# A change to a kernel

A Trainium2 kernel in Tile. Each change is traced through the code before it is run; then its result is given, and at the end why.

## The inputs

From the reference program:

~~~python
D_MODEL = 2048
BATCH = 1
SEQ = 512
DEPTH = 1
DEC_BATCH = 8
DEC_SEQ = 1
PAST_LEN = 4096
PAGE_SIZE = 128
N_META = 16
HEAD_DIM = 64
ATTN_WIDTH = D_MODEL // 2
N_HEADS = ATTN_WIDTH // HEAD_DIM
N_KV_HEADS = N_HEADS // 4
GQA_GROUP = N_HEADS // N_KV_HEADS
WINDOW = 128
BLOCK = 128
ROT_DIM = HEAD_DIM // 4
ROPE_THETA = 500000.0
POOL_WIDTH = D_MODEL - ATTN_WIDTH
POOL_WINDOWS = (2, 4, 8, 16)
N_POOL_GROUPS = len(POOL_WINDOWS)
POOL_GROUP_WIDTH = POOL_WIDTH // N_POOL_GROUPS
POOL_HIST = max(POOL_WINDOWS) - 1
Q_COLS = N_HEADS * HEAD_DIM
KV_COLS = N_KV_HEADS * HEAD_DIM
IN_COLS = Q_COLS + 2 * KV_COLS + POOL_WIDTH
D_FF = ((-(-8 * D_MODEL // 3)) + 255) // 256 * 256
DEEPNORM_ALPHA = (2.0 * DEPTH) ** 0.25
DEEPNORM_BETA = (8.0 * DEPTH) ** -0.25
LN_EPS = 1e-5
NEG_INF = -1e30
kernel_name = "hymba_swa_sink_multiscale_pool_deepnorm_step"
_drawn_inputs = setup_inputs
def setup_inputs(seed: int = 0) -> dict:
    key = jax.random.key(seed)
    ks = jax.random.split(key, 24)
    f32 = jnp.float32
    nrm = lambda k, shape, s: jax.random.normal(k, shape, f32) * s
    w_keep = min(WINDOW, PAST_LEN)
    return {
        "x_prompt": nrm(ks[0], (BATCH, SEQ, D_MODEL), 1.0),
        "x_sample": nrm(ks[1], (DEC_BATCH, DEC_SEQ, D_MODEL), 1.0),
        "cache_k": nrm(ks[2], (DEPTH, DEC_BATCH, w_keep, N_KV_HEADS, HEAD_DIM), 1.0),
        "cache_v": nrm(ks[3], (DEPTH, DEC_BATCH, w_keep, N_KV_HEADS, HEAD_DIM), 1.0),
        "state_pool": nrm(ks[4], (DEPTH, DEC_BATCH, POOL_HIST, POOL_WIDTH), 1.0),
        "meta_tokens": nrm(ks[5], (N_META, D_MODEL), 1.0),
        "ln_in_g": 1.0 + nrm(ks[6], (D_MODEL,), 0.02),
        "ln_in_b": nrm(ks[7], (D_MODEL,), 0.02),
        "w_in": nrm(ks[8], (DEPTH, D_MODEL, IN_COLS), D_MODEL ** -0.5),
        "b_in": nrm(ks[9], (DEPTH, IN_COLS), 0.02),
        "attn_sinks": nrm(ks[10], (DEPTH, N_HEADS), 1.0),
        "w_pool": nrm(ks[11], (DEPTH, N_POOL_GROUPS, POOL_GROUP_WIDTH, POOL_GROUP_WIDTH), POOL_GROUP_WIDTH ** -0.5),
        "pool_scale": 1.0 + nrm(ks[12], (DEPTH, POOL_WIDTH), 0.1),
        "w_o": nrm(ks[13], (DEPTH, D_MODEL, D_MODEL), D_MODEL ** -0.5 * DEEPNORM_BETA),
        "ln1_g": 1.0 + nrm(ks[14], (DEPTH, D_MODEL), 0.02),
        "ln1_b": nrm(ks[15], (DEPTH, D_MODEL), 0.02),
        "w_gate": nrm(ks[16], (DEPTH, D_MODEL, D_FF), D_MODEL ** -0.5),
        "w_up": nrm(ks[17], (DEPTH, D_MODEL, D_FF), D_MODEL ** -0.5),
        "w_down": nrm(ks[18], (DEPTH, D_FF, D_MODEL), D_FF ** -0.5 * DEEPNORM_BETA),
        "ln2_g": 1.0 + nrm(ks[19], (DEPTH, D_MODEL), 0.02),
        "ln2_b": nrm(ks[20], (DEPTH, D_MODEL), 0.02),
    }
def setup_inputs(seed=0):
    import zlib
    import numpy as np
    out = dict(_drawn_inputs(seed))
    spreads = {}
    factors = {'ln_in_g': 2.668,
     'ln_in_b': 2.691,
     'b_in': 7.407,
     'attn_sinks': 8.0,
     'ln1_g': 2.672,
     'ln2_g': 8.497,
     'ln2_b': 8.366,
     'ln1_b': 6.041}
    for name, (base, spread) in spreads.items():
        noise = np.random.default_rng([zlib.crc32(name.encode()), seed]).standard_normal(out[name].shape)
        drawn = base * np.exp(spread * noise) if base else spread * noise
        out[name] = __import__('jax').numpy.asarray(drawn.astype(out[name].dtype))
    for name, factor in factors.items():
        out[name] = (out[name] * factor).astype(out[name].dtype)
    return out
~~~

## The kernel

This version passes the check below. Parts that the changes do not touch are left out, as marked.

~~~python
from contextlib import ExitStack, contextmanager, nullcontext
from itertools import chain
import concourse.bass as bass
import concourse.tile as tile
from concourse import mybir
from concourse._compat import with_exitstack
F32 = mybir.dt.float32
F32R = mybir.dt.float32r
AF = mybir.ActivationFunctionType
ALU = mybir.AluOpType
AX = mybir.AxisListType
P = 128
# ... lines 13 to 16 left out
NS = 8
# ... lines 18 to 27 left out
F_TILES = 44
NPAIR = F_TILES // 2
CH = 11
NCH = F_TILES // CH
# ... lines 32 to 59 left out
def hybrid_step(ctx, tc, xin, w_in, w_o, w_g, w_u, w_d, w_pool, par_d, cst_d, ident_d, ln2gb, kct_d, vc_d, hist_d,
# ... lines 61 to 131 left out
    def step(*engines):
        block = nc.cur_bb.bb
        last = block.instructions[-1]
        yield
        code = block.instructions
        start = next(k for k in reversed(range(len(code))) if code[k] is last) + 1
        new = {}
        for i in code[start:]:
            if i.engine in [e.engine for e in engines]:
                new.setdefault(i.engine, []).append(i)
                for j in behind.get(i.engine, ()):
                    tc.add_manual_dep(i, j, mybir.DependencyInfo(mybir.DependencyClass.NoSync,
                                                                 mybir.DependencyReason.DATA), reason="step")
        behind.update({e: [i.name for i in v][-12:] for e, v in new.items()})
# ... lines 146 to 168 left out
    def full_block(src, name, out, hi, lo, low=None, apart=False, side=None, between=None):
        def mm(w, g, js):
            for kk in range(4):
# ... lines 172 to 175 left out
                if side is not None:
                    next(side)
        js = list(range(len(out)))
        ws = []
        for h in range(2):
            raw = load_raw(src[:, h * 1024:(h + 1) * 1024], f"{name}_{h}")
            for g in range(2):
                with step(nc.scalar, nc.vector) if between else nullcontext():
# ... lines 184 to 211 left out
    with ExitStack() as sa:
# ... lines 213 to 362 left out
        for h in range(2):
            for g in range(4):
# ... lines 365 to 385 left out
                if n < 4:
                    with step(*three):
                        for _ in range((1, 2, 1)[g]):
                            next(later.pop(0))
# ... lines 390 to 591 left out
        def sample_attention():
# ... lines 593 to 604 left out
            prod = pa.tile([P, 8, NS], F32, tag="smp", name="prod")
            nc.vector.tensor_add(prod, qd[:, 0], qd[:, 1])
            for i in range(2):
                ts = slice(4 * i, 4 * i + 4)
                nc.vector.tensor_mul(prod[:, ts, :], prod[:, ts, :], kT[:, i:i + 1, C_S:C_P].to_broadcast([P, 4, NS]))
# ... lines 610 to 613 left out
            nc.tensor.matmul(sp[:64, 256:258], prod.rearrange("p t b -> p (t b)"), cst[:, CIND:CIND + 2],
# ... lines 615 to 659 left out
        def block(n):
            with step(pe):
                if n[0] == "q":
                    qs[int(n[1])] = q_block(int(n[1]))
                else:
                    us.append(u_block(int(n[1]), n == "u7", sample if n == "u6" else None))
                    next(us[-1])
# ... lines 667 to 670 left out
        for t in range(8):
            with step(pe):
# ... lines 673 to 675 left out
                if t >= 6:
                    next(sample)
# ... lines 678 to 681 left out
            if t == 6:
                next(sample)
            with step(pe):
                if t < 7:
                    att_turn(t)
                for u in done:
                    next(u)
                if t == 6:
                    next(sample)
            if t in (3, 5, 6):
                with step(pe):
                    next(pool_group((t - 2) // 2))
            for name in names[1:]:
                block(name)
        with step(pe):
            att_turn(7)
            next(sample)
        g3 = pool_group(3, True)
        for p in range(2):
            with step(pe):
                next(g3)
                next(us[0])
                if p == 0:
                    att_values(7)
                    next(sample)
# ... lines 707 to 755 left out
    def out_proj(h, side=None):
        zs = pb.tile([P, HN], F32, tag="zs", bufs=2)
        for m in range(KT):
# ... lines 759 to 786 left out
            if side is not None:
                next(side, None)
# ... lines 789 to 883 left out
    class Set:
        def __init__(self, w, i, name):
            self.w, self.i, self.name = w, i, name
            self.raw, self.bk, self.p1, self.s3, self.next, self.made = {}, {}, None, False, None, {}
# ... lines 888 to 907 left out
        def prod(self, n, bk, first=True, halves=(0, 1)):
            b = {1: "b11", 2: "b21", 3: "b22", 4: "t4", 5: "t1", 6: "t2", 7: "t3"}[n]
            src = self.source(n)
            for g in halves:
                wh, wl = split(src[:, g * 512:(g + 1) * 512], f"{self.name}_{n}{g}")
                if g == 0 and n == 1:
                    self.early()
                if g == 0 and n == 3 and self.next and (self.next.p1 is not None or self.next.bk):
                    self.next.early()
                for kk in range(4):
                    k = 4 * g + kk
                    sl = slice(kk * P, (kk + 1) * P)
                    hi, lo = bop[b][k // 2]
                    products([bk], wh[:, sl], wl[:, sl], [hi[:, k % 2, :]], [lo[:, k % 2, :]], k == 0 and first, k == 7, True)
# ... lines 922 to 934 left out
        def run(self, c11, c12, c21, c22, side=(), out=None):
# ... lines 936 to 938 left out
            al, de = [self.bk.get(n) for n in (1, 2)]
            if not filled:
                self.p1 = r[:, HALF[0]]
                if al is None:
                    al = bank(f"p1_{self.name}")
                    self.prod(1, al)
                nc.scalar.copy(self.p1, al)
            else:
                al = bank(f"p1_{self.name}")
            ga = bank(f"p7_{self.name}")
            next(side, None)
            self.prod(7, ga)
            next(side, None)
            if de is None:
                de = bank(f"p2_{self.name}")
                self.prod(2, de)
            if filled:
                nc.vector.tensor_add(c22, ga, self.p1)
            else:
                nc.scalar.copy(c22, ga)
            self.prod(6, al, filled)
            next(side, None)
            if filled:
                nc.vector.tensor_add(c21, al, self.p1)
            else:
                nc.scalar.copy(c21, al)
            self.source(5)
            self.prod(4, ga, False, (0,))
            next(side, None)
            nc.vector.tensor_add(c11, de, self.p1)
            if out:
                out(0)
            self.prod(5, al, False)
            next(side, None)
            nc.vector.tensor_add(c22, c22, al)
            self.source(3)
            self.prod(4, ga, False, (1,))
            next(side, None)
            nc.vector.tensor_add(c21, c21, ga)
            if out:
                out(1)
            self.prod(3, al, False)
            if filled:
                nc.vector.tensor_add(c12, al, self.p1)
                return c12
            return al
# ... lines 985 to 1039 left out
    for a, b in zip(sets, sets[1:]):
        a.next = b
# ... lines 1042 to 1048 left out
    for f in (fills[0], g1, fills[0]):
        with step(pe):
            next(f)
    for j, f in enumerate(fills[1:]):
        with tc.high_priority(LP if j < 9 else 0):
            next(g1, None)
# ... lines 1055 to 1121 left out
        if q < 4:
            pl[q] = plp.tile([P, 4, 4, P], F32, tag="pl", name=f"pl{q}", bufs=3)
            for f, (c, x) in enumerate(places):
                nc.sync.dma_start(pl[q][:, f], w_d[c, 4 * q:4 * q + 4, :, x * P:(x + 1) * P].rearrange("m p c -> p m c"))
    def split_plain(q):
        for f in range(4):
            with step(nc.scalar, nc.vector):
                ws[q, f] = split(pl[q][:, f].rearrange("p m c -> p (m c)"), f"dp{q}_{f}")
    def plain_first():
        nonlocal pb, zp, plp
        rp.close()
        plp = Pool(fr)
        at = [up[0], up[0] + 2048, 0]
        plp.rings["pl"] = [[(fr, x) for x in at], 2048, 0]
        for x in at:
            fr.spare = [z for y in fr.spare for z in ((y[0], min(y[1], x)), (max(y[0], x + 2048), y[1])) if z[0] < z[1]]
        pb.close()
        pb, zp = Pool(fr), Pool(Region("mid_c", F32, MDW))
        sp[0].close()
        keep = gp.rings["g"][0][8:16]
        for reg, x in gp.rings["g"][0]:
            if (reg, x) not in keep and reg is rr:
                reg.give(x, 2 * HN)
        sp[:] = [Pool(rr), KT]
        WIDTH.update(wh=512, wl=512)
        def fits(x):
            return any(a <= x and x + 512 <= b for a, b in rr.spare)
        order = [x for a, b in rr.spare[::-1] for x in range(a, b, 512) if fits(x)]
        early = [x for x in order if x >= keep[-1][1]]
        order = early + [x for x in order if x < keep[0][1] and x >= 5120] + [x for x in order if x < 5120]
        order = order[:2 * KT]
        for i, t in enumerate(("wh", "wl")):
            sp[0].rings[t] = [[(rr, x) for x in order[i::2]], 512, 0]
        for x in order:
            rr.spare = [z for y in rr.spare for z in ((y[0], min(y[1], x)), (max(y[0], x + 512), y[1])) if z[0] < z[1]]
        for q in range(3):
            with step(sync):
                load_plain(q)
        split_plain(0)
    def column_pair(c, j):
        A = {(r, b): wd[c, j, r, b] for r in range(2) for b in range(2)}
        tri = ps.tile([P, 3, 512], F32, tag="tri", name=f"tri{c}_{j}", bufs=2)[:, :, :HN]
        ga, de, al = [tri[:, i, :] for i in range(3)]
        ac = acc4[j]
        if c == 0:
            for r in range(2):
                h = ac[:, 2 * r:2 * r + 2, :]
                nc.scalar.activation(h, h, AF.Copy, scale=ALPHA)
        def products_of(n, bk, src, first):
            if (c, j, n) in made:
                wh, wl = made.pop((c, j, n))
            else:
                with step(nc.scalar, nc.vector) if c == NCH - 1 and (n == 2 or j == 7) else nullcontext():
                    wh, wl = split(src(), f"d{c}_{j}_{n}")
            for k in range(KP):
                hi, lo = ops[c][n][k][:, 0, :], ops[c][n][k][:, 1, :]
                products([bk], wh[:, k, :], wl[:, k, :], [hi], [lo], k == 0 and first, k == KP - 1, True)
        def add(t, a, b, op):
            weight_sum(op, A[t], A[a], A[b])
            return A[t]
        source = {1: lambda: A[0, 0], 7: lambda: add((1, 0), (0, 0), (1, 0), nc.vector.tensor_sub), 2: lambda: A[0, 1],
                  6: lambda: add((1, 0), (1, 1), (1, 0), nc.vector.tensor_sub), 4: lambda: A[1, 1],
                  5: lambda: add((0, 0), (1, 0), (0, 0), nc.vector.tensor_add),
                  3: lambda: add((0, 1), (0, 1), (1, 0), nc.vector.tensor_sub)}
        def prod(n, bk, first=True):
            products_of(n, bk, source[n], first)
        def gather(a, b):
            nc.vector.tensor_add(a, a, b)
        if c == NCH - 1 and j == 7:
            raw = {}
            def sums(*ns):
                for n in ns:
                    with step(nc.scalar, nc.vector):
                        raw[n] = source[n]()
            def early(*ns):
                for n in ns:
                    with step(nc.scalar, nc.vector):
                        made[c, j, n] = split(raw[n], f"d{c}_{j}_{n}")
            def collect(a, b):
                with step(nc.vector):
# ... lines 1202 to 1228 stand in the diff
            collect(ac[:, 2:4, :], tri[:, 1:3, :])
            collect(ac[:, 1::2, :], both(x))
            collect(ac[:, 3, :], y)
            yield
            return
        prod(1, al)
        yield
        prod(7, ga)
        gather(ac[:, 1:3, :], tri[:, 0::2, :])
        yield
        prod(2, de)
        yield
        prod(6, al, False)
        gather(ac[:, 0, :], al)
        yield
        prod(4, ga, False)
        yield
        prod(5, al, False)
        gather(ac[:, 0:2, :], tri[:, 0::2, :])
        yield
        prod(3, al, False)
        gather(ac[:, 2:4, :], tri[:, 1:3, :])
        yield
    load_w(0, 0)
    load_ops(0, 10)
    load_w(0, 1)
    load_ops(0, 25)
    load_w(0, 2)
    load_w(0, 3)
    pairs = [(c, j) for c in range(NCH) for j in range(8)]
    g, before = [column_pair(0, j) for j in range(2)]
    for i in range(6):
        next(g)
        next(before)
    next(g)
    load_w(0, 4)
# ... lines 1265 to 1271 stand in the diff
            next(g)
            if c + 1 < NCH:
                if j < 7 and i == 0:
                    load_ops(c + 1, 3 if c else 5 if j == 6 else 4)
                elif j == 7:
                    load_ops(c + 1, (4, 0, 5, 0, 5)[i])
            elif j <= 2 * len(PLAIN):
                if j and i == 1:
                    f, t = j - 1, af[j - 1]
                    ah.append(slot(f"ah{f}", (NTOK,), 8 + 2 * f))
                    al_.append(slot(f"al{f}", (NTOK,), 9 + 2 * f))
                    with step(nc.scalar, nc.vector):
                        nc.scalar.copy(ah[f], t)
                        nc.vector.tensor_sub(al_[f], t, ah[f].bitcast(F32))
                if j < 2 * len(PLAIN) and i == 0:
                    af.append(slot(f"af{j}", (NTOK,), 16 + j).bitcast(F32))
# ... lines 1288 to 1295 stand in the diff
    def down_first(q, between=None):
        hs = DHALF[0]
        out = [bank(f"d{4 * q + i}", hs.stop) for i in range(4)]
        if q < 3:
            split_plain(q + 1)
        for f in range(4):
            wh, wl = ws[q, f]
            if f == 2 and between:
                between()
            with step(nc.tensor):
                for i in range(4):
                    sl = slice(i * P, (i + 1) * P)
                    products([out[i]], wh[:, sl], wl[:, sl], [ah[f][:, hs]], [al_[f][:, hs]], f == 0, f == 3)
        with step(nc.vector):
            for i in range(4):
                a = acc[4 * q + i][:, hs]
                nc.vector.tensor_add(a, a, out[i])
    gb = [[(zp if i and q else pb).tile([P, 512], F32, name=f"gb{i}_{q}") for q in range(4)] for i in range(2)]
    pe, dve, act_ = nc.tensor, nc.vector, nc.scalar
    epsc = pb.tile([P, 1], F32, name="epsc")
    nc.gpsimd.memset(epsc, EPS)
    small = lambda w, name: pb.tile([P, w], F32, name=name)
    class Rows:
        def __init__(self, k):
            self.k, c0 = k, NS + P * k
            self.cs, self.dst, self.z = slice(c0, c0 + P), yp[P * k:P * (k + 1), :], []
            if k == 2:
                self.sum, self.sq, self.mu, self.var = [small(w, f"{n}{k}") for n, w in
                                                        (("sum", 4), ("sq", 4), ("mu", 1), ("var", 1))]
                self.op = ALU.add
            else:
                self.st, mv = small(6 * (4 + (k == 3)), f"st{k}").rearrange("p (a b) -> p a b", b=6), small(2, f"mv{k}")
                self.mv, self.mu, self.var, self.op = mv, mv[:, 0:1], mv[:, 1:2], ALU.subtract
        def turn(self, q, hs, onto):
            tp = bank(f"tz{self.k}_{q}{hs.start}", hs.stop - hs.start)
            for i in range(tp.shape[-1] // P):
                nc.tensor.matmul(tp[:, i * P:(i + 1) * P], acc[4 * q + hs.start // P + i][:, self.cs], ident,
                                 is_transpose=True, start=i == 0 or not onto, stop=not onto, skip_group_check=onto)
            return tp
        def out(self, q, tp, hs=slice(0, 512), n=0):
            if hs.start == 0:
                self.z.append(zp.tile([P, 512], F32, tag="z", name=f"z{self.k}_{q}", bufs=NZ))
            z = self.z[q][:, hs]
            with step(act_):
                if self.k == 2:
                    nc.scalar.activation(z, tp, AF.Identity, accum_out=self.sum[:, q:q + 1])
                else:
                    nc.scalar.copy(z, tp)
            if self.k != 2:
                with step(dve):
                    nc.vector.bn_stats(self.st[:, q + n, :], tp if q == 3 else z)
        def part(self, q):
            with step(pe):
                tp = self.turn(q, slice(0, 512), False)
            self.out(q, tp)
        def onto(self, q, between=None):
            for n, hs in enumerate([slice(0, 256), slice(256, 512)] if (self.k, q) == (3, 3) else [slice(0, 512)]):
                for f in range(4):
                    with step(pe):
                        if f == 0:
                            tp = self.turn(q, hs, True)
                        products([tp], ah[f][:, self.cs], al_[f][:, self.cs], [ws[q, f][0][:, hs]], [ws[q, f][1][:, hs]],
                                 False, f == 3, True)
                    if f == 0 and between:
                        between()
                self.out(q, tp, hs, n)
        def aggregate(self):
            with step(dve):
                nc.vector.bn_aggr(self.mv, self.st.rearrange("p a b -> p (a b)"))
        def mean(self):
            with step(act_):
                nc.scalar.activation(junk[:, 0:4], self.sum, AF.Identity, scale=-1.0 / D, accum_out=self.mu)
        def square(self, q):
            with step(act_):
                nc.scalar.activation(junk, self.z[q], AF.Square, bias=self.mu, accum_out=self.sq[:, q:q + 1])
        def variance(self):
            with step(act_):
                nc.scalar.activation(junk[:, 0:4], self.sq, AF.Identity, scale=1.0 / D, accum_out=self.var)
        def root(self):
            self.t, self.ve, self.r = [small(1, f"{n}{self.k}") for n in ("t", "ve", "r")]
# ... lines 1376 to 1503 left out
    next(closing)
    rows[0].scale(3)
    next(closing)
    rows[1].scale(0)
    next(closing)
# ... lines 1509 to 1554 left out
def _layout(i):
# ... lines 1556 to 1564 left out
    pairs = np.arange(F_TILES).reshape(2, NPAIR).T.reshape(-1)
    w_d = i["w_down"][0].reshape(F_TILES, P, D)[pairs]
# ... lines 1567 to 1631 left out
~~~

## The check

Each version is built for the chip and then run in the instruction-level simulator with its race detector on. The run must end, and the outputs must be finite and agree with the reference within bounds. A version can fail by a data race, a semaphore race, a deadlock, NaN or inf, wrong values, a read of memory that it has not written, or a refusal by the build. The simulator fills memory that was never written with NaN and refuses most reads of bytes that still belong to an earlier tile. Tile gives a tile its slot at its first write; tiles of one tag take their slots in the order in which the code first writes them, while other ready work may be reordered; a deadlock over slots is found when the kernel is built. The race detector takes semaphore waits and drains, with what follows from them, as order. Queue order serves between TensorE's matmuls and transposes, except in the row-tile case below; on another engine it does not order a compute instruction's write after an earlier compute instruction's read, whatever the distance. It also counts as data races, when nothing orders them, two engines on one PSUM bank and 32-partition quadrant, reads included; two matmuls from different row tiles of one tiling mode into one bank and quadrant; and two Pool instructions in which different Q7 cores both read or both write the same 16 partitions, the cores being counted from each operand's start partition. A wait on an engine's compute instruction covers its earlier compute instructions. Most reads of SBUF or PSUM bytes last written under another tensor's name are refused, padding included.

## Change 1, to the kernel above

~~~diff
--- before.py
+++ after.py
@@ -1202,27 +1202,34 @@
                     gather(a, b)
             both = lambda x: x.rearrange("p (o c) -> p o c", o=1).to_broadcast([P, 2, HN])
             x, y = [ps.tile([P, 512], F32, tag=f"end{i}", name=f"end{i}", bufs=1)[:, :HN] for i in range(2)]
-            prod(1, al)
-            yield
-            prod(7, ga)
+            with step(nc.tensor):
+                prod(1, al)
+            yield
+            with step(nc.tensor):
+                prod(7, ga)
             sums(2, 4)
             early(2)
             sums(6, 5)
             early(6)
             sums(3)
             yield
-            prod(2, de)
+            with step(nc.tensor):
+                prod(2, de)
             collect(ac[:, 1:3, :], tri[:, 0::2, :])
             early(4)
             yield
-            prod(6, al, False)
+            with step(nc.tensor):
+                prod(6, al, False)
             early(5, 3)
             yield
-            prod(4, ga, False)
-            yield
-            prod(5, x)
-            yield
-            prod(3, y)
+            with step(nc.tensor):
+                prod(4, ga, False)
+            yield
+            with step(nc.tensor):
+                prod(5, x)
+            yield
+            with step(nc.tensor):
+                prod(3, y)
             plain_first()
             collect(ac[:, 0:2, :], both(al))
             collect(ac[:, 0, :], ga)
@@ -1265,7 +1272,8 @@
     for x, (c, j) in enumerate(pairs[2:], 2):
         g = column_pair(c, j)
         next(g)
-        next(before)
+        with step(nc.tensor) if x + 1 == len(pairs) else nullcontext():
+            next(before)
         if x + 3 < len(pairs):
             load_w(*pairs[x + 3])
         for i in range(5):
@@ -1288,8 +1296,7 @@
                     with step(sync):
                         nc.sync.dma_start(af[j], a_d[j])
         before = g
-    with step(nc.tensor):
-        next(before)
+    next(before)
     acc = [acc4[m % 8][:, 2 - 2 * (m // 8):4 - 2 * (m // 8), :].rearrange("p a c -> p (a c)") for m in range(KT)]
     scope.close()
     ps, banks = ctx.enter_context(tc.tile_pool(name="psD", bufs=8, space=PS)), 8
~~~

### Trace

**Step 1. The hunks, in order.**
Hunk 1, in the `c == NCH - 1 and j == 7` branch of `column_pair`: seven `prod` calls, for 1, 7, 2, 6, 4, 5 and 3, each go inside `with step(nc.tensor)`. The banks concerned are `tri` slots 0 (`ga`), 1 (`de`), 2 (`al`) and the tiles `x`, `y` (tags `end0`, `end1`). No operand, shape, tag, `bufs`, start or stop flag changes.
Hunk 2, in the `pairs[2:]` loop: `next(before)` gets `step(nc.tensor)` on the trip `x + 1 == len(pairs)`, else `nullcontext()`.
Hunk 3: the last `next(before)` loses its outer `step(nc.tensor)`.

**Step 2. What one `step` adds.**
On entry it holds `last = block.instructions[-1]`. On exit it walks `code[start:]`, keeps instructions of the named engines, and for each calls `tc.add_manual_dep(i, j, ... NoSync ...)` with `j` from `behind`, then stores the last 12 names per engine. So it emits no instruction and no semaphore operation. It adds order edges, each from an instruction just traced to names stored when an earlier step closed. `behind.update` comes after the walk, so a step cannot point at itself.

**Step 3. Do nested steps spoil the bookkeeping?**
Inside `prod(1, al)`, `products_of` finds no `made[3, 7, 1]` and opens `with step(nc.scalar, nc.vector)`, since `c == NCH - 1` and `j == 7`. The inner step closes first and stores only scalar and vector names. The outer keeps only `nc.tensor` instructions: the filter is `i.engine in [e.engine for e in engines]`. The two sets are disjoint, so `behind` for tensor is untouched by the inner exit. The same holds for `prod(7, ga)`. For 2, 6, 4, 5 and 3, the `sums` and `early` calls have filled `made` before: `early(2)` and `early(6)` precede `prod(2, de)`, `early(4)` follows it, and `early(5, 3)` precedes `prod(4, ga, False)`. Each `made.pop` therefore finds its key, and no inner step opens.

**Step 4. Is a `step` held open over a `yield`?**
That could make outside instructions fall in its range. In hunk 1 every `yield` stands at the branch's own indentation, after its `with` closes. In hunk 2 the `with` surrounds a complete `next(before)`, which returns at the generator's next yield. Nothing is left open.

**Step 5. Counting yields.**
`NCH = 44 // 11 = 4`, so there are 32 pairs. The ordinary path yields after 1, 7, 2, 6, 4, 5 and 3: seven. The last branch also yields seven times, the seventh after the collects. Before the loop, `g` for (0,0) gets 6 + 1 = 7 and `before` for (0,1) gets 6. Trip x = 2: `g` is (0,2), gets 1, `before` (0,1) gets its seventh, and `g` gets 5 more for 6. A middle trip, x = 16, is the same with (2,0) and (1,7). Last trip, x = 31: `g` is (3,7), whose first `next` runs `prod(1, al)`; then `next(before)` is the seventh of (3,6), running `prod(3, al, False)` and `gather(ac[:, 2:4, :], tri[:, 1:3, :])` under the new step. Five more give `g` 7, 2, 6, 4, 5. The final `next(before)` runs `prod(3, y)`, `plain_first()` and the collects. No `StopIteration` arises.

**Step 6. Does the tensor chain close a cycle?**
The chain is: `behind` from an earlier tensor step, then (3,7) prod 1, (3,6) prod 3, (3,7) prods 7, 2, 6, 4, 5, 3. This is the order in which the code traces them. Each edge points to an earlier instruction. Data edges also run from code order, for instance `prod(6, al, False)` after `collect(ac[:, 1:3, :], tri[:, 0::2, :])`, which reads `al`; that collect needs prods 1 and 7, both earlier in the chain. The vector and scalar chains through `sums`, `early` and `collect` are in code order as well. A graph whose edges all point backwards in one order has no cycle.

**Step 7. Can slots turn the order into a deadlock?**
`tri` has `bufs=2`. Tile (3,7) is first written by `prod(1, al)` at x = 31. The slot it needs belongs to (3,5), whose last reader is the gather in the seventh `next` at x = 30, earlier in code. The other slot holds (3,6), which the new chain makes prod 3 finish after (3,7) prod 1. Would (3,7) prod 1 wait for (3,6)? With two slots it needs only (3,5) released, so no. For `end0` and `end1`, `bufs=1` each, there is one tile each, written by prods 5 and 3. PSUM within these tags is 2 × 3 + 2 = 8 banks, unchanged.
The split tiles `wh`, `wl`: the chain delays readers only behind readers of earlier splits: (3,7) prod 1, then (3,6) prod 3, matching the split order in code. For the rest, the order of `early` is 2, 6, 4, 5, 3 and that of the prods is 2, 6, 4, 5, 3. The two orders agree, so an older split is never held behind a younger one.

**Step 8. Is accumulation altered?**
`al` gets prod 1 with `first` true and prod 6 with `first=False`; `ga` gets prod 7, then prod 4 with `False`; `de`, `x`, `y` are single groups. The PSUM page of the Trainium skill says a `first_mm` matmul clears bits over its whole bank and quadrants. Each group here sits in its own 512-column slot, one 2 KiB bank, so a changed interleaving of groups cannot clear another's bits. The mid-group read of `ga` and `al` by the collect stays between prods 1/7 and 6/4 through the bytes they share.

**Step 9. Does hunk 3 lose an order that something needed?**
The old outer step caught tensor instructions in `prod(3, y)`, `plain_first()` and the collects. `plain_first` issues DMAs under `step(sync)` and splits under `step(nc.scalar, nc.vector)`; the collects are vector. The tensor work printed there is prod 3, which the new inner step still covers. The following `down_first` thus still finds prod 3's last names in `behind`. The body of `split` is left out, but its step names only scalar and vector.

**Step 10. Could an edge weaken a needed wait?**
The new edges are NoSync and join tensor to tensor only. The tensor engine page of the skill says matmuls start and complete in program order, so such a pair needs no semaphore save across row tiles, and these products print no partition slicing of operands. Reads of `tri`, `x`, `y` by vector keep the waits Tile derives from accesses, since no access has changed.

**Step 11. Names and syntax.**
`with step(nc.tensor) if ... else nullcontext():` parses as one conditional expression; `nullcontext` is imported. `nc.tensor` has an `.engine`, as the removed line used it in the same way. No new operand exists.

**Step 12. Weighing.**
The change only pins tensor order to code order near the end of the down projection. The riskiest point is the first write of the (3,7) `tri` tile ahead of (3,6) prod 3, closed by `bufs=2` and the (3,5) gather on trip 30. What remains is the unprinted slot handling of the split rings, which the matching orders in step 7 make unlikely to bite. The forecast is that the version will pass.

Verdict before the run: it passes the check (chance of passing: 90 in 100).

### Result

The version passed the check.

## Why change 1 passed

A near version deadlocked:

~~~text
DeadlockException: cap-gate deadlock; caps={fr_sb_56: 1, rr_sb_56: 1, mid_a_sb_56: 1, o_psA_69: 1, sc_psA_69: 4, pt_psA_69: 1, mm_psA_69: 2, mid_b_sb_56: 1, bank_psB_3872: 8, tri_psC_15807: 2, end0_psC_15807: 1, end1_psC_15807: 1, mid_c_sb_56: 1, bank_psD_20180: 8}: Deadlock detected!
  line 1635, in kernel: with tile.TileContext(nc, schedule_with_timeline_sim=True, auto_bufs=True) as tc:
~~~

From that version to this one:

~~~diff
--- before.py
+++ after.py
@@ -1273,5 +1273,6 @@
         g = column_pair(c, j)
         next(g)
-        next(before)
+        with step(nc.tensor) if x + 1 == len(pairs) else nullcontext():
+            next(before)
         if x + 3 < len(pairs):
             load_w(*pairs[x + 3])
@@ -1296,6 +1297,5 @@
                         nc.sync.dma_start(af[j], a_d[j])
         before = g
-    with step(nc.tensor):
-        next(before)
+    next(before)
     acc = [acc4[m % 8][:, 2 - 2 * (m // 8):4 - 2 * (m // 8), :].rearrange("p a c -> p (a c)") for m in range(KT)]
     scope.close()
~~~

The riskiest place is the last `next(before)`, which resumes the final `column_pair` and so runs `prod(3, y)` inside its new `with step(nc.tensor)`. A step ends with `behind.update`, which stores the last 12 names per engine. If another `step(nc.tensor)` stood around that call, its exit would walk `code[start:]` again, meet the same matmuls, and call `tc.add_manual_dep(i, j, ...)` with `j` taken from those matmuls' own names. Each of the stored instructions would then be tied to itself and, in both directions, to the others: a cycle, whichever way the edge points.

The near version had exactly that, `with step(nc.tensor):` around the last `next(before)`. Its build stopped with "cap-gate deadlock". The message names no instructions, but the printed code forms this cycle, and it is enough by itself to leave those matmuls without any possible order. The bare `next(before)` removes the second walk. The repair's other line puts a step around `prod(3, al, False)` of pair (3,6), which has no inner tensor step, so it makes no such cycle.

The kernel before the change kept the same outer step safely, because `prod(3, y)` had no inner tensor step there. The steps nested inside the new tensor steps of the passing version name only `nc.scalar` and `nc.vector`, so they store no tensor names. The rule comes from the code of `step`: two nested steps must not share an engine. With its cycle found while building, the near version gives no program for a chip.

The trace in hindsight. The forecast was right, but the decisive hazard was not named. Step 3 came closest: it cleared nested steps because "The two sets are disjoint", which holds in this version. Step 9 saw that "the new inner step still covers" prod 3, yet not that keeping the outer step too would form a cycle.

Step 2 is false: "so a step cannot point at itself". It can, when an inner step on the same engine has already stored its names before the outer exit walks them.

Step 7 rested partly on split rings that are left out, and step 10 on unprinted operand slicing. The pass settles the doubt over the split rings for the build and simulator only.

To carry over. When a helper adds order edges on exit from names that it stored earlier, check every nesting of it, through generators too: an outer and an inner `step` on one engine tie instructions to themselves.
